# A change to a kernel

A Trainium2 kernel in raw Bass. Each change is traced through the code before it is run; then its result is given, and at the end why.

## The inputs

From the reference program:

~~~python
D_MODEL = 1024
BATCH = 1
SEQ = 1024
DEPTH = 1
RET_HEADS = 4
RET_DK = 128
RET_DV = 128
RET_CHUNK = 128
RET_W = RET_HEADS * RET_DK
RET_VW = RET_HEADS * RET_DV
ATT_Q_HEADS = 8
ATT_KV_HEADS = 2
ATT_HD = 64
ATT_QW = ATT_Q_HEADS * ATT_HD
ATT_KVW = ATT_KV_HEADS * ATT_HD
WINDOW = 128
ATT_BLOCK = 128
ROPE_THETA = 10000.0
D_FF = 2752
EPS = 1e-6
IN_SIZES = (RET_W, RET_W, RET_VW, RET_VW, ATT_QW, ATT_KVW, ATT_KVW, D_MODEL, D_MODEL)
IN_COLS = sum(IN_SIZES)
IN_SPLITS = tuple(int(v) for v in np.cumsum(IN_SIZES)[:-1])
kernel_name = "hybrid_retention_swa_macaron_block"
_drawn_inputs = setup_inputs
def setup_inputs(seed: int = 0) -> dict:
    key = jax.random.key(seed)
    ks = jax.random.split(key, 20)
    def w(k, shape, fan_in):
        return jax.random.normal(k, shape, jnp.float32) * (fan_in ** -0.5)
    def gain(k, n):
        return 1.0 + 0.02 * jax.random.normal(k, (DEPTH, n), jnp.float32)
    base_decay = np.log(-np.log(1.0 - 2.0 ** (-5.0 - np.arange(RET_HEADS)))).astype(np.float32)
    x = jax.random.normal(ks[0], (BATCH, SEQ, D_MODEL), jnp.float32)
    return {
        "x": x,
        "norm_ffn1": gain(ks[1], D_MODEL),
        "ffn1_w_in": w(ks[2], (DEPTH, D_MODEL, 2 * D_FF), D_MODEL),
        "ffn1_w_out": w(ks[3], (DEPTH, D_FF, D_MODEL), D_FF),
        "norm_mix": gain(ks[4], D_MODEL),
        "w_in": w(ks[5], (DEPTH, D_MODEL, IN_COLS), D_MODEL),
        "ret_decay_fwd": jnp.asarray(base_decay)[None] + 0.05 * jax.random.normal(ks[6], (DEPTH, RET_HEADS), jnp.float32),
        "ret_decay_bwd": jnp.asarray(base_decay)[None] + 0.05 * jax.random.normal(ks[7], (DEPTH, RET_HEADS), jnp.float32),
        "ret_gn_gain": gain(ks[8], RET_VW),
        "w_ret_out": w(ks[9], (DEPTH, RET_VW, D_MODEL), RET_VW),
        "att_sink": 0.5 * jax.random.normal(ks[10], (DEPTH, ATT_Q_HEADS), jnp.float32),
        "w_att_out": w(ks[11], (DEPTH, ATT_QW, D_MODEL), ATT_QW),
        "w_out": w(ks[12], (DEPTH, D_MODEL, D_MODEL), D_MODEL),
        "norm_ffn2": gain(ks[13], D_MODEL),
        "ffn2_w_in": w(ks[14], (DEPTH, D_MODEL, 2 * D_FF), D_MODEL),
        "ffn2_w_out": w(ks[15], (DEPTH, D_FF, D_MODEL), D_FF),
        "norm_final": 1.0 + 0.02 * jax.random.normal(ks[16], (D_MODEL,), jnp.float32),
    }
def setup_inputs(seed=0):
    import zlib
    import numpy as np
    out = dict(_drawn_inputs(seed))
    spreads = {}
    factors = {'norm_ffn1': 5.513,
     'norm_mix': 4.344,
     'ret_gn_gain': 24.035,
     'att_sink': 8.0,
     'norm_ffn2': 20.06,
     'norm_final': 8.167}
    for name, (base, spread) in spreads.items():
        noise = np.random.default_rng([zlib.crc32(name.encode()), seed]).standard_normal(out[name].shape)
        drawn = base * np.exp(spread * noise) if base else spread * noise
        out[name] = __import__('jax').numpy.asarray(drawn.astype(out[name].dtype))
    for name, factor in factors.items():
        out[name] = (out[name] * factor).astype(out[name].dtype)
    return out
~~~

## The kernel

This version passes the check below. Parts that the changes do not touch are left out, as marked.

~~~python
from contextlib import ExitStack
import numpy as np
import concourse.bass as bass
from concourse import mybir
F32 = mybir.dt.float32
F32R = mybir.dt.float32r
BF16 = mybir.dt.bfloat16
ALU = mybir.AluOpType
ACT = mybir.ActivationFunctionType
AX = mybir.AxisListType
P = 128
TOK = 1024
HALF = 512
D = 1024
KT = D // P
# ... lines 16 to 19 left out
CH = 8
QA = 4
GRP = 4
EPS = 1e-6
DK_SCALE = 128 ** -0.5
HD_SCALE = 64 ** -0.5
BIG = -1e30
SEED = 1
BANK_OF = (0, 1, 0, 2, 0, 2, 0)
OPENS = (True, True, False, True, False, False, False)
NPROD = 7
T1, T2, T3, T4 = range(4)
NP = FB
NQ = (FB + 1) // 2
MO = (0, 1, 2, 3)
MO_LAST = (0, 3, 1, 2)
CHUNKS = (((0, 1), (0, 1)), ((2, 3), (2, 3)), ((4, 5), (0, 1)), ((6, 7), (2, 3)), ((8, 9, 10), (0, 1, 2)))
LASTC = len(CHUNKS) - 1
DORDER = (MO, MO, MO, MO, MO_LAST)
NS = 4 * len(CHUNKS)
# ... lines 40 to 45 stand in the diff
SQ_AT = (0, KT, 2 * KT - 2, 3 * KT - 2)
HALF_SQ = ((0, 1), (1, 1), (0, 0), (1, 0))
LAST_PRODUCTS = (0, 3, 2, 5, 4, 1, 6)
SPLITS = ([(0, r, False) for r in range(NPROD)] + [(1, r, False) for r in (0, 1, 2, 5, 4, 6, 3)]
          + [(c, r, False) for c in range(2, LASTC) for r in range(NPROD)] + [(LASTC, r, False) for r in range(6)]
          + [(LASTC, 0, True), (LASTC, 1, True), (LASTC, 6, False)] + [(LASTC, r, True) for r in range(2, NPROD)])
U_TAIL1 = 0
U_RET = 1
RET_UNITS = 6
U_ATT = U_RET + RH * RET_UNITS
U_GATE = U_ATT + QA + 2
U_MERGE = U_GATE + KT
U_OUT = U_MERGE + KT
U_TAIL2 = U_OUT + KT
KB = 1024
AT_X = 16512
AT_AHI = AT_X + 32 * KB
AT_ALO = AT_AHI + 32 * KB
# ... lines 64 to 73 left out
AT_RSTD = AT_W + 42 * KB
AT_MATS = AT_RSTD + 4 * KB
AT_SMALL = AT_MATS + 2 * 512
def block_program(nc, xT, wstream, win, wout, wodd, mats, grids, cols, params, rope, band, outT, x_spill, gate_spill,
                  b_spill):
    with ExitStack() as ctx:
        at = nc.alloc_sbuf_tensor_at
        def sem(name):
            return ctx.enter_context(nc.semaphore(name))
        ps = ctx.enter_context(nc.psum_tensor("ps", [P, 8, HALF], F32))
# ... lines 84 to 94 left out
        rstd = at("rstd", [P, TOK], F32, offset=AT_RSTD)
# ... lines 96 to 113 left out
        gain = [par[:, 8 * p:8 * p + 8] for p in range(4)]
# ... lines 115 to 145 left out
        L, R = slice(0, HALF), slice(HALF, TOK)
# ... lines 147 to 212 left out
        unit_done = sem("unit_done")
        evac = sem("evac")
        ahi_done, alo_done = sem("ahi_done"), sem("alo_done")
        bhi_done, blo_done = sem("bhi_done"), sem("blo_done")
        wa_loaded, wb_loaded = sem("wa_loaded"), sem("wb_loaded")
        comb1, hi1, lo1, prod1 = sem("comb1"), sem("hi1"), sem("lo1"), sem("prod1")
        traw, thi, tlo = sem("traw"), sem("thi"), sem("tlo")
        p1_copied, u2_copied, p5_copied = sem("p1_copied"), sem("u2_copied"), sem("p5_copied")
        c11_done, c12_done, c21_done, c22_done = sem("c11_done"), sem("c12_done"), sem("c21_done"), sem("c22_done")
        g2_scaled = sem("g2_scaled")
        silu1_done, silu2_done, sr1_done, sr2_done = sem("silu1_done"), sem("silu2_done"), sem("sr1_done"), sem("sr2_done")
        b1_done, b2_done = sem("b1_done"), sem("b2_done")
        tail_step, tail_b = sem("tail_step"), sem("tail_b")
        craw = sem("craw")
        b_stored = [sem(f"b_stored{r}") for r in range(NPROD)]
        raw_loaded = [sem(f"raw_loaded{r}") for r in range(NPROD)]
        khi, klo = sem("khi"), sem("klo")
# ... lines 230 to 235 stand in the diff
        sums_done, std_done, rinv_done = sem("sums_done"), sem("std_done"), sem("rinv_done")
        spread_done, rstd_done = sem("spread_done"), sem("rstd_done")
        prep_act, prep_dve = sem("prep_act"), sem("prep_dve")
        rope_ready, rot_term, rotated = sem("rope_ready"), sem("rot_term"), sem("rotated")
        att_term = sem("att_term")
        k_turned, k_nat, v_turned, v_nat = sem("k_turned"), sem("k_nat"), sem("v_turned"), sem("v_nat")
        q_decayed, scored, sc_done = sem("q_decayed"), sem("scored"), sem("sc_done")
        kvf_done, kvb_done, sf_done, sb_done = sem("kvf_done"), sem("kvb_done"), sem("sf_done"), sem("sb_done")
        g_silu, y_done, y_sb, cen_done = sem("g_silu"), sem("y_done"), sem("y_sb"), sem("cen_done")
        mat_ready, ylo_done, sqhi_done, sqlo_done = sem("mat_ready"), sem("ylo_done"), sem("sqhi_done"), sem("sqlo_done")
        ysq_done, var_done, ystd_done = sem("ysq_done"), sem("var_done"), sem("ystd_done")
        yinv_done, ynorm_done, yret_done = sem("yinv_done"), sem("ynorm_done"), sem("yret_done")
        pads, kmask_done, bands_loaded = sem("pads"), sem("kmask_done"), sem("bands_loaded")
        va_turned, va_nat = sem("va_turned"), sem("va_nat")
        qs_done, vs_done = sem("qs_done"), sem("vs_done")
        half_done, half_evac = sem("half_done"), sem("half_evac")
        s_done, banded, max_done = sem("s_done"), sem("banded"), sem("max_done")
# ... lines 253 to 257 left out
        out_done = sem("out_done")
# ... lines 259 to 271 left out
        def of_pair(J, scale, off):
            i, c = J
            return scale * c + off if i is None else (2 * scale) * i + (scale * c + off)
        def of_tiles(Q, scale, off):
            i, c = Q
            return scale * c + off if i is None else scale * i + (scale * c + off)
# ... lines 278 to 290 left out
        def moving(t, a, r, ks):
            k4 = slice(ks.start + K4, ks.stop + K4)
            return (a[:, ks, L], a[:, k4, L], t[:, T2, ks, :], t[:, T1, ks, :], t[:, T3, ks, :], a[:, k4, R],
                    t[:, T4, ks, :])[r]
        def slots(c, late=False):
            ks = CHUNKS[c][1]
            return slice(2, 3) if late else slice(ks[0], ks[0] + 2)
# ... lines 298 to 359 left out
        def _(sp):
# ... lines 361 to 480 left out
            sp.wait_ge(wlo_done, U_RET + 1)
            load_w(U_RET + 1, 0)
            sp.wait_ge(prod2, NPROD * NS)
            load_w(U_RET + 2, 1)
            with sp.Fori(2, (U_OUT + 1) // 2) as i:
                for b in range(2):
                    load_w(2 * i + b, b)
            load_w(U_OUT + 1, 0)
            sp.wait_ge(blo_done, SEED + KT)
            sp.wait_ge(x_spilled, 16 * KT)
            for j, m in enumerate(XO):
                sp.wait_ge(x_back, 16 * (j + SEED))
                sp.dma_start(x[:, m, :], x_spill[m, :, :]).then_inc(x_back, 16)
                n = U_OUT + 2 + j
                if n <= U_TAIL2:
                    load_w(n, n % 2)
            sp.wait_ge(wlo_done, U_OUT + KT)
# ... lines 498 to 506 stand in the diff
        def _(pe):
            def k_step(out_banks, k, w3, mhi, mlo, r, first, final):
                wh, wl = w3
                for part, (w, mv) in enumerate(((wh, mhi), (wh, mlo), (wl, mhi))):
                    for half, bank in enumerate(out_banks):
                        if bank is not None:
                            mm = pe.matmul(ps[:, bank, :], w[0:r, k, :],
                                           mv[0:r, k, HALF * half:HALF * half + HALF],
                                           start=first and part == 0, stop=final and part == 2)
                return mm
            def pass3(out_banks, k_range, parity, mhi, mlo, rows=None, ready=None, between=None, read=None):
                last = None
                w3 = (w_hi[:, parity, :, :], w_lo[:, parity, :, :])
                for k in k_range:
                    if ready is not None:
                        ready(k)
                    r = P if rows is None or k != k_range[-1] else rows
# ... lines 524 to 537 left out
            def of_rstd(t):
                return rstd[:, P * t:P * t + P]
            def sums_of_half(bank, h):
                pe.wait_ge(acc_done, ACC_AT[3] + (ADDS if h == 1 else ADDS + 2))
                column_sums(bank, 0, of_rstd, range(4 * h, 4 * h + 4)).then_inc(sums_done, 1)
# ... lines 543 to 545 left out
            def spread(nth, bank, chunks=range(CH)):
                pe.wait_ge(rinv_done, nth)
                for t in chunks:
                    mm = pe.matmul(ps[:, bank + t // 4, P * (t % 4):P * (t % 4) + P], rinv[:, t:t + 1].to_broadcast([P, P]),
                                   ident, start=True, stop=True)
                mm.then_inc(spread_done, 1)
            def product(bank, r, ks, w3, opens, ready=None):
                wh, wl = w3
                for n, k in enumerate(ks):
                    if ready is not None:
                        ready(n)
                    one = slice(k, k + 1)
                    mhi, mlo = (flat(moving(t, a, r, one)) for t, a in ((t_hi, a_hi), (t_lo, a_lo)))
                    for part, (w, mv) in enumerate(((wh, mhi), (wh, mlo), (wl, mhi))):
                        mm = pe.matmul(ps[:, bank, :], w(n), mv, start=opens and n == 0 and part == 0,
                                       stop=n == len(ks) - 1 and part == 2, skip_group_check=True)
# ... lines 562 to 567 left out
            def product1(J, set_at, r, ready=None, ks=range(K4)):
# ... lines 569 to 571 left out
                elif r == 2:
                    pe.wait_ge(lo1, of_pair(J, 4, 2))
                    pe.wait_ge(p1_copied, of_pair(J, 1, 1))
                elif r == 4:
                    pe.wait_ge(lo1, of_pair(J, 4, 3))
                    pe.wait_ge(u2_copied, of_pair(J, 1, 1))
                elif r == 5:
                    pe.wait_ge(p5_copied, of_pair(J, 1, 1))
                elif r == 6:
# ... lines 581 to 586 left out
                for r in range(NPROD):
                    product1(J, set_at, r)
            def pair_out(f, s):
                b, S, c = s % 2, NS * f + s, s // 4
                set_at = 3 * (1 - b)
                for r in products_of(s):
                    if r == 0:
                        pe.wait_ge(lo2_done, 2 * S + 1)
                        if s < 2:
                            pe.wait_ge(c21_done, NP * f + NP - 1 + s)
                        else:
                            pe.wait_ge(xacc, NPROD * (S - 1))
                    elif r == (5 if s == NS - 1 else 4):
                        pe.wait_ge(lo2_done, 2 * S + 2)
                    if r == 3 and s == 1:
                        pe.wait_ge(b2_done, NP * (f + 1))
                    if r == 2:
                        pe.wait_ge(xacc, read_count(f, s, 1))
# ... lines 605 to 610 stand in the diff
            def first_rows(g):
                pe.wait_ge(sq_done, 4 * g + 4)
                for half in range(2):
                    for j in range(4):
                        mm = pe.matmul(ps[32 * j:32 * j + 32, 3 + half, :], one_col.to_broadcast([P, 32]),
                                       sq1[4 * g + j][:, half, :], start=g == 0, stop=g == 1)
                mm.then_inc(sq_summed, 1)
            def first_sums():
                pe.wait_ge(rows_copied, 1)
                column_sums(5, 0, of_rstd).then_inc(first_total, 1)
            def first_steps():
                tw = (tw_hi, tw_lo)
                for k in range(K4):
                    pe.wait_ge(alo_done, 2 * k + 1)
                    if k == 0:
                        pe.wait_ge(wlo_done, U_TAIL1 + 1)
                    k_step((6, 7), k, tw, a_hi, a_lo, P, k == 0, False)
                    pe.wait_ge(alo_done, 2 * k + 2)
# ... lines 629 to 633 left out
                    for r in range(2):
                        wh, wl = weights1(r)
                        one = slice(k, k + 1)
                        mhi, mlo = (flat(moving(t, a, r, one)) for t, a in ((t_hi, a_hi), (t_lo, a_lo)))
                        for part, (w, mv) in enumerate(((wh, mhi), (wh, mlo), (wl, mhi))):
                            mm = pe.matmul(ps[:, r, :], w(k), mv, start=k == 0 and part == 0,
                                           stop=k == K4 - 1 and part == 2, skip_group_check=True)
# ... lines 641 to 647 left out
            def ffn(f):
# ... lines 649 to 651 left out
                else:
# ... lines 653 to 655 left out
                    for j, k in enumerate(XO):
# ... lines 657 to 665 left out
                if f == 1:
                    spread(3, 3)
                product1(J0, 0, 4, t_at + 3)
                product1(J0, 0, 5)
                if f == 0:
                    spread(1, 3)
                product1(J0, 0, 6, t_at + 4)
                pe.wait_ge(rstd_done, 2 * f + 1)
# ... lines 674 to 687 left out
            def two_pass(bank, exact, mhi, mlo):
                for part, moving in enumerate((mhi, mlo)):
                    for half in range(2):
                        mm = pe.matmul(ps[:, bank + half, :], exact, moving[:, HALF * half:HALF * half + HALF],
                                       start=part == 0, stop=part == 1)
# ... lines 693 to 696 left out
            def retention_head(h, between=None):
# ... lines 698 to 723 left out
                for c in range(CH):
                    s = slice(P * c, P * c + P)
# ... lines 726 to 740 left out
            retention_head(0, lambda k: spread(2, 6) if k == 0 else None)
# ... lines 742 to 747 left out
            def scores(i, kv):
                for a in range(GRP):
                    rows = slice(64 * (a % 2), 64 * (a % 2) + 64)
# ... lines 751 to 765 left out
            def value_part(bank, kv, j):
                mine = slice(64 * kv, 64 * kv + 64)
# ... lines 768 to 817 left out
            def last_block(k):
                if k == 1:
                    for j in range(3):
                        turn_p(CH - 1, 1, j)
                elif k == 2:
                    last_values()
            pe.wait_ge(vs_done, CH)
            pe.wait_ge(half_evac, CH + SEED)
            pe.wait_ge(exp_done, 2 * CH - 1 + (1 + SEED))
            merge_unit(0, 0, lambda k: pe.wait_ge(alo_done, y_at + k + 1), last_block)
            merge_unit(0, 1)
            with pe.Fori(1, KT // 2) as i:
                for b in range(2):
                    merge_unit(i, b)
            m_at = SEED
            with pe.Fori(0, KT // 2) as i:
                for b in range(2):
                    n = U_OUT + b
# ... lines 836 to 842 stand in the diff
        @block.scalar
        def _(act):
            def settle():
                act.nop(nofuse=True)
            def split(n, parity, src=None):
                act.wait_ge(w_loaded[parity], 8 * n + (0 if parity == 0 else 24))
                act.wait_ge(unit_done, n - 1)
                act.activation(w_hi[:, parity, :, :], stage[:, parity if src is None else src, :, :], ACT.Copy
                               ).then_inc(whi_done, 1)
            def high(p, m):
                act.activation(a_hi[:, m, :], x[:, m, :], ACT.Copy, scale=gain[p][:, m:m + 1]).then_inc(ahi_done, 1)
            def root(total, to=slice(0, CH), copies=1):
                act.activation(std[:, to], total, ACT.Sqrt, bias=eps_col, scale=1.0 / (copies * D)).then_inc(std_done, 1)
            def spread_out(nth, bank):
                act.wait_ge(spread_done, nth)
                act.activation(rstd[:, :], slot(bank), ACT.Copy).then_inc(rstd_done, 1)
            def decay_tables():
                act.activation(lg[:, :], decay_in, ACT.Exp).then_inc(prep_act, 1)
                act.wait_ge(grid_loaded, 16)
                act.wait_ge(prep_dve, 1)
                act.activation(kdec[:, 0:4], lg[:, 0:4], ACT.Exp, scale=col[:, 1:2]).then_inc(prep_act, 1)
                act.activation(kdec[:, 4:8], lg[:, 4:8], ACT.Exp, scale=col[:, 0:1]).then_inc(prep_act, 1)
                act.activation(gchunk[:, :], lg[:, :], ACT.Exp, scale=float(P)).then_inc(prep_act, 1)
                for h in range(RH):
                    act.activation(rowf[:, h, :], grid[:, 2, :], ACT.Exp, scale=lg[:, h:h + 1]).then_inc(prep_act, 1)
                    act.activation(rowb[:, h, :], grid[:, 3, :], ACT.Exp, scale=lg[:, 4 + h:5 + h]).then_inc(prep_act, 1)
                act.wait_ge(prep_dve, 1 + 2 * RH)
                act.activation(dmat[:, :, :], dmat[:, :, :], ACT.Exp).then_inc(prep_act, 1)
            def high1(g):
                lo, hi = GROUP1[g]
                act.activation(slots1(hi_a, hi_b, lo, hi), staged(lo, hi), ACT.Copy).then_inc(hi1, 1)
# ... lines 874 to 887 left out
            def t_high(f, t, count):
                act.wait_ge(traw, 20 * f + count)
                src = {T1: x[:, 0:K4, L], T2: x[:, K4:KT, R], T3: x[:, 0:K4, R], T4: x[:, K4:KT, L]}[t]
                act.activation(t_hi[:, t, :, :], src, ACT.Copy).then_inc(thi, 1)
            def silu_first(J):
                act.wait_ge(c21_done, of_pair(J, 1, 0))
                act.activation(gb[:, L], gb[:, L], ACT.Silu).then_inc(silu1_done, 1)
            def silu_second(J):
                act.wait_ge(g2_scaled, of_pair(J, 1, 1))
                act.activation(gb[:, R], gb[:, R], ACT.Silu).then_inc(silu2_done, 1)
            def copy_p1(J, set_at, to=None):
                act.wait_ge(prod1, of_pair(J, NPROD, 1))
                need(act, c11_done, of_pair(J, 1, 0))
                act.activation(tmp[:, :] if to is None else to, ps[:, set_at, :], ACT.Copy).then_inc(p1_copied, 1)
            def copy_u2(J, set_at, to=None):
                act.wait_ge(prod1, of_pair(J, NPROD, 3))
                need(act, b2_done, of_pair(J, 1, 0))
                act.activation(ub[:, R] if to is None else to, ps[:, set_at, :], ACT.Copy).then_inc(u2_copied, 1)
            def copy_p5(J, set_at):
                act.wait_ge(prod1, of_pair(J, NPROD, 4))
                act.activation(gb[:, R], ps[:, set_at + 2, :], ACT.Copy).then_inc(p5_copied, 1)
# ... lines 909 to 915 left out
            def high2(f, s, groups=(0, 1)):
# ... lines 917 to 921 left out
                elif s == 1:
# ... lines 923 to 925 left out
                for g in groups:
                    lo, hi = ((0, 4), (4, NPROD))[g]
                    for n, (k0, k1, *src) in enumerate(parts):
                        act.wait_ge(comb2, sums_before(f, s) + 4 * n + 3 + g)
                        h = act.activation(hi2[b][:, lo:hi, k0:k1, :], src[g], ACT.Copy)
                    h.then_inc(hi2_done, 1)
            def combo_high(f, c, r, late=False):
# ... lines 933 to 936 left out
                h = act.activation(moving(t_hi, a_hi, r, ks), f32(moving(t_lo, a_lo, r, ks)), ACT.Copy)
                bank = raw_bank(c, r, late)
                if bank is not None:
                    if bank == 0:
                        act.wait_ge(c21_done, NP * (f + 1))
                    elif c > 0:
                        before = IN_PSUM[IN_PSUM.index((c, 4 if r == 5 else r, late)) - 1]
                        act.wait_ge(klo, nth_split(f, *before))
                    h = act.activation(raw_in_psum(c, r, late), f32(moving(t_lo, a_lo, r, ks)), ACT.Copy)
# ... lines 946 to 978 left out
            def square2(f, t):
                m = XL[t]
# ... lines 981 to 985 left out
                act.activation(sq2[t % 4], two(x[:, m, :]), ACT.Square).then_inc(sq_done, 1)
            def half_square(f, n):
                u, h = HALF_SQ[n]
                m = XL[KT - 2 + u]
                act.wait_ge(xacc, NPROD * (NS * f + NS - 1) + 4 + n)
                act.wait_ge(acc_done, ACC_AT[2 * f + 1] + 2 + u)
                act.activation(sq2[2 + u][:, h, :], x[:, m, (L, R)[h]], ACT.Square).then_inc(sq_half, 1)
# ... lines 993 to 996 left out
            def copy_products(f):
                act.wait_ge(klo, nth_split(f, 0, 5))
                act.wait_ge(b2_done, NP * (f + 1))
                act.activation(ps[:, 6, :], b22, ACT.Copy)
                act.wait_ge(b1_done, NP * (f + 1))
                act.activation(ps[:, 7, :], b21, ACT.Copy).then_inc(b_copied, 1)
            def ffn_out(f):
# ... lines 1004 to 1010 left out
                for s in range(2, NS - 1):
# ... lines 1012 to 1025 left out
                    elif s == 3:
                        stored_all()
                        load_w2(f, 4)
                        load_w2(f, 5)
                    elif s == NS - 4:
                        for r in range(2, NPROD):
                            combo_high(f, LASTC, r, late=True)
                        act.wait_ge(prod2, NPROD * (S0 + s))
                        load_w2(f, s + 2)
                    elif s < NS - 2:
                        act.wait_ge(lo2_done, 2 * (S0 + s + 1))
                        load_w2(f, s + 2)
                act.wait_ge(lo2_done, 2 * (S0 + NS - 1))
                for t in range(4):
                    square2(f, t)
                high2(f, NS - 1)
                if f == 0:
                    high(1, XK[0])
                    act.wait_ge(lo2_done, 2 * NS)
# ... lines 1045 to 1056 stand in the diff
                    root(ps[:, 6, 4:CH], slice(4, CH))
                else:
# ... lines 1059 to 1065 stand in the diff
                        high(1, XK[4 + n])
# ... lines 1067 to 1074 stand in the diff
                    act.wait_ge(comb1, 3)
                    high1(1)
                    act.wait_ge(sq_summed, 2)
                    act.activation(rstd[:, :], slot(3), ACT.Copy).then_inc(rows_copied, 1)
                    t_high(f, T2, 16)
                    t_high(f, T1, 16)
                    copy_p1(J0, 0, tmp0)
                    act.wait_ge(wlo_done, 1)
                    act.wait_ge(comb1, 4)
                    high1(2)
                    t_high(f, T3, 16)
                    act.wait_ge(first_total, 1)
                    root(ps[:, 5, 0:CH], copies=32)
                    high1(3)
                else:
                    act.wait_ge(wa_loaded, 16 * (NP + 1))
                    act.wait_ge(unit_done, U_TAIL2)
                    high1(0)
# ... lines 1093 to 1139 left out
            act.activation(tw_hi[:, :, :], stage[:, 1, :, :], ACT.Copy).then_inc(whi_done, 1)
            act.wait_ge(par_loaded, 16)
            for t, m in enumerate(XO):
                act.wait_ge(x_loaded[m], 16)
                high(0, m)
                act.activation(sq1[t], two(x[:, m, :]), ACT.Square).then_inc(sq_done, 1)
# ... lines 1146 to 1161 left out
            act.activation(mat_r[:, 1, :], center, ACT.Copy).then_inc(mat_ready, 1)
            spread_out(2, 6)
            def retention_head(h, last=False):
# ... lines 1165 to 1171 left out
                act.activation(k_f[:, :], slot(4), ACT.Copy, scale=span(kdec, h, 1))
                act.activation(k_b[:, :], slot(4), ACT.Copy, scale=span(kdec, h + 4, 1)).then_inc(k_nat, 1)
                ret_split(4)
                act.wait_ge(v_turned, h + 1)
                act.activation(v_n[:, :], slot(6), ACT.Copy).then_inc(v_nat, 1)
# ... lines 1177 to 1187 left out
                act.activation(y_hi[:, :], slot(6), ACT.Copy).then_inc(y_sb, 1)
# ... lines 1189 to 1195 left out
                act.activation(sq_hi[:, :], k_b[:, :], ACT.Copy).then_inc(sqhi_done, 1)
                ret_split(7)
                act.wait_ge(var_done, h + 1)
                act.activation(k_f[:, :], slot(6), ACT.Sqrt, bias=eps_col, scale=1.0 / P).then_inc(ystd_done, 1)
# ... lines 1200 to 1207 left out
            def exps(i, kv):
                act.wait_ge(bias_done, 2 * i + (kv + 1))
                for a in range(GRP):
                    act.activation(pr[kv][:, a, :], ps[:, 2 + a, 0:3 * P], ACT.Exp, bias=negm[:, a:a + 1],
                                   scale=HD_SCALE, accum_out=rsum[:, a:a + 1])
                act.activation(esnk[:, :], snk[:, :], ACT.Exp).then_inc(exp_done, 1)
            def evac_pT(i, kv, after=None):
                for j in range(3):
                    act.wait_ge(p_turned, 6 * i + (3 * kv + j + 1 + SEED))
                    act.activation(pT[kv][:, j, :], ps[:, 6 + (3 * kv + j) % 2, :], ACT.Copy).then_inc(pT_done, 1)
                    if after is not None:
                        after(j)
            def ret_high(t):
                act.wait_ge(gate_read, t + 1)
                act.activation(a_hi[:, t, :], y_ret[:, t, :], ACT.Copy).then_inc(ahi_done, 1)
# ... lines 1223 to 1226 left out
            def output(i, bank=6):
                act.wait_ge(pv_done, i + (1 + SEED))
                settle()
                act.activation(y_att[:, :, bass.ds(i * P, P)], ps[:, bank, :].rearrange("p (a n) -> p a n", a=QA),
                               ACT.Copy).then_inc(yatt_done, 1)
            def attention_block(i, n, b, before, after=None):
# ... lines 1233 to 1235 left out
                else:
                    act.wait_ge(va_turned, 1)
                    act.activation(vpad[:, 1:1 + CH, :].rearrange("p a n -> p (a n)"), slot(6), ACT.Copy).then_inc(va_nat, 1)
# ... lines 1239 to 1253 left out
            early, late = slice(0, TOK - P), slice(TOK - P, TOK)
            def att_high(t):
                act.activation(a_hi[:, RH + t, early], y_att[:, t, early], ACT.Copy).then_inc(att_hi, 1)
# ... lines 1257 to 1265 left out
            act.activation(a_hi[:, RH:2 * RH, late], ps[:, 0, :].rearrange("p (a n) -> p a n", a=QA), ACT.Copy
# ... lines 1267 to 1272 left out
            def merge_step(i, b, last=False):
# ... lines 1274 to 1279 left out
                act.activation(tile(b_hi, 2 * i + b), merged[:, :], ACT.Copy).then_inc(bhi_done, 1)
# ... lines 1281 to 1290 left out
            for j, m in enumerate(XO):
# ... lines 1292 to 1297 left out
                act.activation((gs, sg)[j % 2][:, :], x[:, m, :], ACT.Square).then_inc(sq_done, 1)
            ffn(1)
        @block.vector
        def _(dve):
            def recip(nth, to=slice(0, CH)):
                dve.wait_ge(std_done, nth)
                dve.reciprocal(rinv[:, to], std[:, to]).then_inc(rinv_done, 1)
            def a_low_half(p, m, t, h):
                part = (L, R)[h]
                dve.wait_ge(ahi_done, t + 1)
                low = dve.scalar_tensor_tensor(out=a_lo[:, m, part], in0=x[:, m, part], scalar=gain[p][:, m:m + 1],
                                               in1=f32(a_hi[:, m, part]), op0=ALU.mult, op1=ALU.subtract)
                if h == 1:
                    low.then_inc(alo_done, 1)
            def a_low(p, m, t):
                dve.wait_ge(ahi_done, t + 1)
                dve.scalar_tensor_tensor(out=a_lo[:, m, :], in0=x[:, m, :], scalar=gain[p][:, m:m + 1],
# ... lines 1315 to 1329 left out
            def t_raw(f, k, which, after):
                g, ng = gain[2 * f], neg_gain[:, f, k:k + 1]
# ... lines 1332 to 1335 left out
                if which == 0:
                    dve.tensor_scalar(x[:, k, R], x[:, k, R], g[:, k:k + 1], None, ALU.mult).then_inc(traw, 1)
                    return
                out, first, by, second, op = {
                    T1 + 1: (x[:, k, L], x[:, k, L], ng, x[:, k, R], ALU.add),
                    T2 + 1: (x[:, k4, R], x[:, k4, R], g4, x[:, k, L], ALU.subtract),
                    T3 + 1: (x[:, k, R], x[:, k4, R], g4, x[:, k, R], ALU.subtract),
                    T4 + 1: (x[:, k4, L], x[:, k4, L], g4, x[:, k4, R], ALU.subtract)}[which]
                dve.scalar_tensor_tensor(out=out, in0=first, scalar=by, in1=second, op0=ALU.mult, op1=op).then_inc(traw, 1)
            def t_low(f, t, nth):
                src = {T1: x[:, 0:K4, L], T2: x[:, K4:KT, R], T3: x[:, 0:K4, R], T4: x[:, K4:KT, L]}[t]
# ... lines 1347 to 1364 left out
            def c11(J, set_at, part=None):
# ... lines 1366 to 1368 left out
                dve.tensor_tensor(ub[:, L], ps[:, set_at + 1, :], tmp[:, :] if part is None else part, ALU.add
                                  ).then_inc(c11_done, 1)
            def c22(J, set_at):
                dve.wait_ge(prod1, of_pair(J, NPROD, 5))
                dve.wait_ge(p5_copied, of_pair(J, 1, 1))
                dve.tensor_tensor(gb[:, R], ps[:, set_at, :], gb[:, R], ALU.add).then_inc(c22_done, 1)
            def c12(J, set_at, part=None, to=None):
                dve.wait_ge(prod1, of_pair(J, NPROD, 6))
                dve.wait_ge(u2_copied, of_pair(J, 1, 1))
                dve.tensor_tensor(ub[:, R] if to is None else to, ps[:, set_at + 2, :], ub[:, R] if part is None else part,
                                  ALU.add).then_inc(c12_done, 1)
            def c21(J, set_at):
                dve.wait_ge(prod1, of_pair(J, NPROD, 7))
                dve.tensor_tensor(gb[:, L], ps[:, set_at, :], rstd[:, L], ALU.mult).then_inc(c21_done, 1)
            def product_left(J, to, Q):
# ... lines 1384 to 1387 left out
                dve.tensor_tensor(b11 if to == 0 else b21, ub[:, L], gb[:, L], ALU.mult).then_inc(b1_done, 1)
            def product_right(J, to, Q, up=None):
# ... lines 1390 to 1394 left out
                dve.tensor_tensor(b12 if to == 0 else b22, ub[:, R] if up is None else up, gb[:, R], ALU.mult).then_inc(b2_done, 1)
# ... lines 1396 to 1431 left out
            def add_read(f, s, n, bank, m, part):
# ... lines 1433 to 1435 left out
                dve.scalar_tensor_tensor(out=x[:, m, part], in0=ps[:, bank, :], scalar=0.5, in1=x[:, m, part],
                                         op0=ALU.mult, op1=ALU.add).then_inc(xacc, 1)
            def reads(f, s, extra):
# ... lines 1439 to 1443 left out
                place = {1: (0, m, L), 2: (1, m, L), 3: (0, m, R), 4: (2, m + K4, R), 5: (0, m + K4, R), 6: (2, m, R),
                         7: (0, m + K4, L)}
                for n in reads_of(s):
                    bk, j, part = place[n]
                    add_read(f, s, n, bank + bk, j, part)
                    extra(n)
            def add_squares(f, k):
                n = ACC_AT[2 * f + 1] + k
                dve.wait_ge(sq_done, SQ_AT[2 * f + 1] + k + 2)
                if k == 0:
                    dve.tensor_tensor(two(rstd[:, :]), sq2[0], sq2[1], ALU.add).then_inc(acc_done, 1)
                else:
                    dve.wait_ge(acc_done, n)
                    dve.tensor_tensor(two(rstd[:, :]), two(rstd[:, :]), sq2[(k + 1) % 4], ALU.add).then_inc(acc_done, 1)
            def add_half(f, n):
                u, h = HALF_SQ[n]
                part = (L, R)[h]
                dve.wait_ge(sq_half, 4 * f + n + 1)
                dve.wait_ge(acc_done, ACC_AT[2 * f + 1] + 5 + n)
                dve.tensor_tensor(rstd[:, part], rstd[:, part], sq2[2 + u][:, h, :], ALU.add).then_inc(acc_done, 1)
            def add_tile(f, u):
# ... lines 1465 to 1467 left out
                dve.tensor_tensor(two(rstd[:, :]), two(rstd[:, :]), sq2[2 + u], ALU.add).then_inc(acc_done, 1)
# ... lines 1469 to 1479 left out
            def ffn_out(f):
                J, Q = (None, NP * f + NP - 1), (None, NQ * f + NQ - 1)
                for s in range(NS):
                    def extra(n):
                        if s == 0:
                            if n in (1, 3, 5):
                                combo_low(f, 0, {1: 4, 3: 5, 5: 6}[n])
                            elif n == 2:
                                product_right(J, 1, Q, ps[:, 2, :])
                            elif n == 7:
                                product_left(J, 1, Q)
                        if s == 1 and n == 5:
                            dve.wait_ge(b_copied, f + 1)
                            second_combo(Q, ps[:, 6, :])
                        if s == 1 and n == 6:
                            third_combo(Q, ps[:, 7, :])
                        if n in split_at(s):
                            combo_low(f, s // 4 + 1, split_at(s)[n])
                        for r in late_split_at(s).get(n, ()):
                            combo_low(f, LASTC, r, late=True)
                        if s == NS - 3 and n == 6:
                            add_squares(f, 0)
                        elif s == NS - 2 and n in (1, 7):
                            add_squares(f, 1 if n == 1 else 2)
                        elif s == NS - 1 and n in (1, 4):
                            add_squares(f, 3 if n == 1 else 4)
                        if f == 0 and s == NS - 2 and n >= 4:
                            a_low_half(1, XK[(n - 4) // 2], KT + (n - 4) // 2, n % 2)
# ... lines 1508 to 1524 stand in the diff
                if f == 0:
                    low1(J0, 1)
                    t_low(f, T2, 1)
                    t_low(f, T1, 2)
                    low1(J0, 2)
                    t_low(f, T3, 3)
                    for k in range(K4):
                        t_raw(f, k, T4 + 1, 16)
                    low1(J0, 3)
                    recip(1)
                    c22(J0, 0)
                    low1(nxt, 0)
                    t_low(f, T4, 4)
                else:
                    t_low(f, T2, 1)
                    low1(J0, 1)
                    t_low(f, T1, 2)
                    t_low(f, T3, 3)
                    low1(J0, 2)
                    recip(3)
# ... lines 1545 to 1552 left out
                dve.wait_ge(rstd_done, 2 * f + 1)
# ... lines 1554 to 1560 left out
                dve.tensor_tensor(tail_in, ps[:, 6:8, :], two(rstd[:, :]), ALU.mult).then_inc(evac, 1)
# ... lines 1562 to 1587 left out
            for f in range(2):
                dve.tensor_scalar(neg_gain[:, f, :], gain[2 * f][:, 0:K4], -1.0, None, ALU.mult).then_inc(neg_done, 1)
            dve.wait_ge(neg_done, 2)
            for t, m in enumerate(XO):
                a_low(0, m, t)
                if t % 2 == 1:
# ... lines 1594 to 1598 left out
                    dve.wait_ge(sq_done, t + 1)
# ... lines 1600 to 1603 left out
            def scale_rope(k):
                dve.wait_ge(rope_loaded, 32 * (k + 1))
                dve.tensor_tensor(cosr[:, :], cosr[:, :], rstd[:, :], ALU.mult).then_inc(rope_ready, 1)
                dve.tensor_tensor(sinr[:, :], sinr[:, :], rstd[:, :], ALU.mult).then_inc(rope_ready, 1)
# ... lines 1608 to 1615 left out
            def rotate_heads(n, bank, term, even, j):
                dve.wait_ge(unit_done, n + 1)
                for r in (32, 0, 96, 64):
                    to, of = slice(r ^ 32, (r ^ 32) + 32), slice(r, r + 32)
# ... lines 1620 to 1623 left out
            def scaled(n, bank, out):
                dve.wait_ge(unit_done, n + 1)
                dve.tensor_tensor(out, slot(bank), rstd[:, :], ALU.mult).then_inc(evac, 1)
            decay_tables()
            recip(2)
            dve.wait_ge(rstd_done, 2)
# ... lines 1630 to 1634 left out
            def retention_head(h, last=False):
# ... lines 1636 to 1660 left out
                for k, c in enumerate(range(CH - 2, -1, -1)):
# ... lines 1662 to 1714 left out
            for kv in range(2):
                of = slice(64 * kv, 64 * kv + 64)
                for to in (slice(0, 64), slice(64, P)):
# ... lines 1718 to 1721 left out
            def maxima(i, kv):
                c0 = 2 * i + kv
                dve.wait_ge(s_done, c0 + (1 + SEED))
                for side, s in enumerate((ps[:, 2:6, 0:P], ps[:, 2:6, 2 * P:3 * P])):
# ... lines 1726 to 1749 left out
            def attention_block(i, n, b, stored_gates, last=False):
# ... lines 1751 to 1754 left out
                dve.tensor_tensor(raw[:, 0:HALF], ps[:, 0, :], rstd[:, 0:HALF], ALU.mult).then_inc(half_evac, 1)
# ... lines 1756 to 1762 left out
                dve.tensor_tensor(raw[:, HALF:TOK], ps[:, 1, :], rstd[:, HALF:TOK], ALU.mult).then_inc(evac, 1)
# ... lines 1764 to 1774 left out
            early, late = slice(0, TOK - P), slice(TOK - P, TOK)
# ... lines 1776 to 1781 left out
            dve.memset(rstd[:, :], 0.0).then_inc(acc_zero, 1)
# ... lines 1783 to 1798 left out
            for j, m in enumerate(XO):
                n = U_OUT + j
                dve.wait_ge(x_back, 16 * (j + 1 + SEED))
                dve.wait_ge(unit_done, n + 1)
                dve.tensor_tensor(x[:, m, :], slot(4 + 2 * (n % 2)), x[:, m, :], ALU.add).then_inc(evac, 1)
                a_low(2, m, 3 * KT + j)
                if j % 2 == 1:
                    k = j // 2
                    if k == K4 - 1:
                        low1((None, NP), 0)
                    dve.wait_ge(sq_done, SQ_AT[2] + j + 1)
                    dve.wait_ge(x_spilled, 16 * (KT + j + 1))
                    dve.wait_ge(alo_done, 3 * KT + j + 1)
                    for which, after in ((0, 0), (T1 + 1, 1), (T3 + 1, 2), (T2 + 1, 3), (T4 + 1, 4)):
                        t_raw(1, k, which, 5 * k + after if after else 0)
            weight_sums((None, NP))
            ffn(1)
            def scale_half(m, part, bank):
# ... lines 1817 to 1828 stand in the diff
            def split(n, parity):
                pool.wait_ge(whi_done, n + 1)
                pool.tensor_tensor(w_lo[:, parity, :, :], stage[:, parity, :, :], f32(w_hi[:, parity, :, :]),
                                   ALU.subtract).then_inc(wlo_done, 1)
            def accumulate(p, t, src):
                n = ACC_AT[p] + t
                pool.wait_ge(sq_done, SQ_AT[p] + t + 1)
                need(pool, acc_done, n)
                pool.tensor_tensor(two(rstd[:, :]), two(rstd[:, :]), src, ALU.add).then_inc(acc_done, 1)
            def scale_first(J):
                pool.wait_ge(silu1_done, of_pair(J, 1, 1))
                pool.tensor_tensor(gb[:, L], gb[:, L], rstd[:, L], ALU.mult).then_inc(sr1_done, 1)
            def scale_second(J):
                pool.wait_ge(c22_done, of_pair(J, 1, 1))
                pool.tensor_tensor(gb[:, R], gb[:, R], rstd[:, R], ALU.mult).then_inc(g2_scaled, 1)
                pool.wait_ge(silu2_done, of_pair(J, 1, 1))
                pool.tensor_tensor(gb[:, R], gb[:, R], rstd[:, R], ALU.mult).then_inc(sr2_done, 1)
            def first_combo(Q):
# ... lines 1847 to 1870 left out
            def weight_sums2(f, s):
                pool.wait_ge(w2_loaded[s % 2], weights_in(f, s))
                for n, (k0, k1, g0, g1) in enumerate(raw_weights(s)):
# ... lines 1874 to 1882 left out
            def low2(f, s, g):
# ... lines 1884 to 1889 left out
                elif s == 1 and g == 0:
# ... lines 1891 to 1896 left out
            def ffn(f):
# ... lines 1898 to 1900 left out
                pool.wait_ge(rstd_done, 2 * f + 1)
# ... lines 1902 to 1953 left out
            with pool.Fori(0, CH // 2) as it:
                for b in range(2):
                    i = 2 * it + b
                    n = 2 * it + (U_GATE + b)
                    pool.wait_ge(s_done, 2 * i + SEED)
                    pool.wait_ge(rotated, 2 * RH + QA)
                    pool.tensor_copy(qs[:, :, :], q_a[:, :, bass.ds(i * P, P)]).then_inc(qs_done, 1)
                    split(n + 1, (U_GATE + b + 1) % 2)
                    pool.wait_ge(pv_done, i + SEED)
                    pool.wait_ge(va_nat, 1)
                    pool.wait_ge(pads, 4)
                    pool.tensor_copy(vs[:, 0, :, :], vpad[:, bass.ds(i, 3), 0:64])
                    pool.tensor_copy(vs[:, 1, :, :], vpad[:, bass.ds(i, 3), 64:128]).then_inc(vs_done, 1)
            with pool.Fori(0, KT // 2) as i:
                for b in range(2):
                    split(2 * i + (U_MERGE + b + 1), (U_MERGE + b + 1) % 2)
            pool.wait_ge(acc_zero, 1)
            for j in range(KT):
# ... lines 1972 to 1977 stand in the diff
    mats = np.stack([np.eye(P), np.eye(P) - 1.0 / P], axis=1).astype(np.float32)
    grids = np.stack([np.maximum(rel, 0), np.maximum(-rel, 0), np.broadcast_to(n + 1, (P, P)),
                      np.broadcast_to(P - n, (P, P))], axis=1).astype(np.float32)
    cols = np.stack([p, P - 1 - p, np.full(P, EPS), np.ones(P)], axis=1).astype(np.float32)
    pos = np.arange(TOK, dtype=np.float32)
    rope = []
    for half in (64, 32):
        sign = np.where(p % (2 * half) < half, 1.0, -1.0)[:, None]
        inv = (np.float32(10000.0) ** (-np.arange(half, dtype=np.float32) / np.float32(half))).astype(np.float32)
        ang = (pos[None, :] * inv[p % half][:, None]).astype(np.float32)
        rope += [np.cos(ang), np.sin(ang) * sign]
    rope = np.stack(rope).astype(np.float32)
    left = np.where(rel >= 0, 0.0, BIG)
    right = np.where(rel <= 0, 0.0, BIG)
    out = np.full((P, P), BIG)
    band = np.stack([np.concatenate([out] + [left] * (CH - 1), axis=1),
                     np.concatenate([right] * (CH - 1) + [out], axis=1)], axis=1).astype(mybir.dt.np(BF16))
    return mats, grids, cols, rope, band
# ... lines 1996 to 2054 left out
~~~

## The check

Each version is built for the chip and then run in the instruction-level simulator with its race detector on. The run must end, and the outputs must be finite and agree with the reference within bounds. A version can fail by a data race, a semaphore race, a deadlock, NaN or inf, wrong values, a read of memory that it has not written, or a refusal by the build. The simulator fills memory that was never written with NaN and refuses most reads of bytes that still belong to an earlier tile.

## Change 1, to the kernel above

~~~diff
--- before.py
+++ after.py
@@ -40,6 +40,8 @@
 NSPLIT = NPROD * (len(CHUNKS) + 1)
 XO = (0, 4, 1, 5, 2, 6, 3, 7)
 XL = (0, 4, 3, 7, 1, 5, 2, 6)
+OUT_POOL = XL[:2]
+OUT_DVE = XL[2:]
 XK = (7, 3, 0, 1, 4, 5, 2, 6)
 ADDS = KT - 1
 ACC_AT = (0, 0, ADDS, ADDS + KT)
@@ -230,6 +232,7 @@
         b_copied = sem("b_copied")
         w2_loaded = [sem("w2_loaded0"), sem("w2_loaded1")]
         comb2, hi2_done, lo2_done, prod2, xacc = sem("comb2"), sem("hi2_done"), sem("lo2_done"), sem("prod2"), sem("xacc")
+        gain_done, pool_out = sem("gain_done"), sem("pool_out")
         acc_zero, sq_done, acc_done, sq_summed = sem("acc_zero"), sem("sq_done"), sem("acc_done"), sem("sq_summed")
         rows_copied, first_total = sem("rows_copied"), sem("first_total")
         neg_done, sq_half = sem("neg_done"), sem("sq_half")
@@ -498,9 +501,12 @@
             load_wa(NP)
             load_wb(NP)
             ffn(1)
-            for h, part in ((1, R), (0, L)):
-                for m in range(KT):
-                    sp.wait_ge(out_done, KT * (1 - h) + m + 1)
+            for h, part in enumerate((R, L)):
+                for j, m in enumerate(OUT_DVE + OUT_POOL):
+                    if j < len(OUT_DVE):
+                        sp.wait_ge(out_done, len(OUT_DVE) * h + j + 1)
+                    else:
+                        sp.wait_ge(pool_out, len(OUT_POOL) * h + j - len(OUT_DVE) + 1)
                     sp.dma_start(outT[m, :, part], x[:, m, part]).then_inc(stored, 16)
             sp.wait_ge(stored, 32 * KT)
         @block.tensor
@@ -605,6 +611,8 @@
                     elif r >= 4:
                         pe.wait_ge(xacc, read_count(f, s, r - 1))
                     def ready(n):
+                        if f == 1 and s == NS - 1 and r == 6 and n == 1:
+                            sums_of_half(6, 1)
                         if s % 4 == 0 and n != 1:
                             pe.wait_ge(klo, nth_split(f, c, r, late=n == 2))
                     product(set_at + BANK_OF[r], r, CHUNKS[c][1], weights2(b, r), OPENS[r], ready).then_inc(prod2, 1)
@@ -836,7 +844,6 @@
                     unit(2 * i + n, n % 2, 4 + 2 * (n % 2), b_hi, b_lo,
                          (lambda k: pe.wait_ge(blo_done, m_at + k + 1)) if b == 0 else None)
             ffn(1)
-            sums_of_half(6, 1)
             spread(4, 4, range(4, CH))
             sums_of_half(6, 0)
             spread(5, 4, range(4))
@@ -1045,12 +1052,16 @@
                     high(1, XK[1])
                 for t in range(4, 6):
                     square2(f, t)
+                if f == 1:
+                    act.wait_ge(sq_done, SQ_AT[3] + 2)
+                    for m in OUT_POOL:
+                        act.activation(x[:, m, :], x[:, m, :], ACT.Copy, scale=gain[3][:, m:m + 1]).then_inc(gain_done, 1)
                 if f == 0:
                     act.wait_ge(prod2, end - NPROD + 1)
                     for j in range(2, 4):
                         high(1, XK[j])
                     split(U_RET, 1, 0)
-                for n in range(2 if f == 0 else 3):
+                for n in range(2):
                     half_square(f, n)
                 if f == 1:
                     act.wait_ge(sums_done, 3)
@@ -1059,7 +1070,7 @@
                     act.wait_ge(prod2, end - 1)
                     for j in range(4, 6):
                         high(1, XK[j])
-                for n in range(2 if f == 0 else 3, 4):
+                for n in range(2, 4):
                     half_square(f, n)
                     if f == 0:
                         spill(XL[4 + n])
@@ -1067,8 +1078,12 @@
                 if f == 0:
                     act.dma_start(grid[:, :, :], grids).then_inc(grid_loaded, 16)
                 else:
+                    act.wait_ge(spread_done, 4)
+                    act.activation(rstd[:, R], ps[:, 5, :], ACT.Copy).then_inc(rstd_done, 1)
                     act.wait_ge(sums_done, 4)
                     root(ps[:, 6, 0:4], slice(0, 4))
+                    act.wait_ge(spread_done, 5)
+                    act.activation(rstd[:, L], ps[:, 4, :], ACT.Copy).then_inc(rstd_done, 1)
             def ffn(f):
                 J0 = (None, NP * f)
                 if f == 0:
@@ -1508,17 +1523,17 @@
                         if f == 0 and s == NS - 1 and n in (3, 6, 5, 2):
                             j, h = {3: (2, 0), 6: (2, 1), 5: (3, 0), 2: (3, 1)}[n]
                             a_low_half(1, XK[j], KT + j, h)
-                        if f == 1 and s == NS - 1 and n in (5, 2, 7):
-                            add_half(f, {5: 0, 2: 1, 7: 2}[n])
+                        if f == 1 and s == NS - 1 and n in (6, 5):
+                            add_half(f, 0 if n == 6 else 1)
+                        elif f == 1 and s == NS - 1 and n == 2:
+                            recip(4, slice(4, CH))
+                            add_half(f, 2)
                     reads(f, s, extra)
                 if f == 0:
                     for j in range(4, KT):
                         a_low(1, XK[j], KT + j)
                     for u in range(2):
                         add_tile(f, u)
-                else:
-                    recip(4, slice(4, CH))
-                    add_half(f, 3)
             def ffn(f):
                 J0, Q0 = (None, NP * f), (None, NQ * f)
                 nxt = (None, NP * f + 1)
@@ -1817,12 +1832,14 @@
                 dve.scalar_tensor_tensor(out=x[:, m, part], in0=x[:, m, part], scalar=gain[3][:, m:m + 1], in1=ps[:, bank, :],
                                          op0=ALU.mult, op1=ALU.mult).then_inc(out_done, 1)
             dve.wait_ge(spread_done, 4)
-            for m in range(KT):
+            for j, m in enumerate(OUT_DVE):
                 scale_half(m, R, 5)
-                if m == 2:
+                if j == 0:
+                    add_half(1, 3)
+                if j == 3:
                     recip(5, slice(0, 4))
             dve.wait_ge(spread_done, 5)
-            for m in range(KT):
+            for m in OUT_DVE:
                 scale_half(m, L, 4)
         @block.gpsimd
         def _(pool):
@@ -1972,6 +1989,11 @@
                 split(U_OUT + j + 1, (U_OUT + j + 1) % 2)
                 accumulate(2, j, two((gs, sg)[j % 2][:, :]))
             ffn(1)
+            pool.wait_ge(gain_done, len(OUT_POOL))
+            for h, part in enumerate((R, L)):
+                pool.wait_ge(rstd_done, 4 + h)
+                for m in OUT_POOL:
+                    pool.tensor_tensor(x[:, m, part], x[:, m, part], rstd[:, part], ALU.mult).then_inc(pool_out, 1)
 def _tables():
     p, n = np.arange(P), np.arange(P)
     rel = (n[None, :] - p[:, None]).astype(np.float32)
~~~

### Trace

1. Hunks in order.
 - Constants: `OUT_POOL = XL[:2]` = (0, 4); `OUT_DVE = XL[2:]` = (3, 7, 1, 5, 2, 6).
 - Semaphores `gain_done` and `pool_out` are added.
 - SP: stores follow `OUT_DVE + OUT_POOL` and wait on `out_done` or `pool_out`.
 - PE: `sums_of_half(6, 1)` moves from after `ffn(1)` into `ready` of the last step, r = 6, n = 1 (bank 6, `rstd`, `sums_done`).
 - ACT: gain is applied to x tiles 0 and 4; half squares split 2 + 2; PSUM banks 5 and 4 are copied to `rstd[:, R]` and `rstd[:, L]` with `rstd_done`.
 - DVE: `add_half` calls and `recip(4)` move; the final scaling covers six tiles.
 - Pool: multiplies tiles 0 and 4 by `rstd`, incrementing `pool_out`.

2. Counts first. NS = 20, ADDS = 7, ACC_AT = (0, 0, 7, 15), SQ_AT = (0, 8, 14, 22). For f = 1, `add_squares` k = 0..4 bring `acc_done` to 16..20. `add_half` n = 0..3 bring it to 21..24, each waiting for 15 + 5 + n = 20..23. `sums_of_half` waits for 22 (h = 1) and 24 (h = 0). HALF_SQ gives n = 0, 1 the right half of tiles 2 and 6, and n = 2, 3 the left half. So 22 means the right sum is complete.

3. Can PE's wait inside the last product close a cycle? Step 19 has b = 1, `set_at = 0`, m = 2, with products (0, 3, 2, 5, 4, 1, 6). The body of `reads_of` is left out. The shared banks (r = 0, 2, 4, 6 in bank 0; 3, 5 in bank 2; 1 in bank 1) and the place table fit the read order 1, 4, 3, 6, 5, 2, 7. Read 6 is xacc base+4 and finishes tile 2 R; read 5 is base+5 and finishes tile 6 R; read 2 is base+6; read 7 is base+7. These match `half_square`'s `+ 4 + n`.
 At PE's stop, the six products before r = 6 are issued with their increments. DVE does read 6 and `add_half(0)`, waiting for `sq_half` 5; ACT needs only base+4. It then does read 5 and `add_half(1)`, waiting for `sq_half` 6; ACT needs base+5. `acc_done` reaches 22 with nothing from r = 6. PE is released.

4. DVE after read 2: `recip(4, slice(4, CH))` waits for `std_done` 4, which comes from ACT's root after `act.wait_ge(sums_done, 3)`, given by PE in step 3. Then `add_half(f, 2)` waits for `sq_half` 7, whose ACT side needs base+6. Read 2's `then_inc(xacc, 1)` precedes `extra(n)`, so it is present. Read 7 then needs r = 6, which PE finishes unaided. This chain has no loop.

5. Does DVE reach `add_half(0)` with its prerequisites met? ACT first runs `square2` 4 and 5, then the gain copies, whose wait is `SQ_AT[3] + 2` = 24. Squares so far: 8 + 6 + 8 = 22, plus t = 0, 1 gives 24. `add_squares` k = 4 sits at n = 4, before read 6, and waits for 22 + 6 = 28, the sixth square. `add_half` at n = 6 finds `acc_done` 20.
 Buffers: `half_square` into `sq2[2 + u]` waits for 17 or 18, reached by k = 1 and k = 2, which are the readers of `sq2[2]` and `sq2[3]`.

6. Does the column sum inside an open accumulation hurt it? Product r = 6 accumulates in bank 0; the sums go to bank 6. Per the Trainium skill's PSUM page, `first_mm` clears only the bank that holds the output, so bank 0 keeps its bits. Bank 6 held raw operands and `b22`. Their consumers are DVE splits and combinations, and PE has waited on `klo` in step 16 with `late=n == 2`; `acc_done` 22 comes later still from DVE. `column_sums` itself is left out but its call is unchanged.

7. Bank 6's second use: `sums_of_half(6, 0)` follows `spread(4, ...)`, which waits for `rinv_done` 4, hence for ACT's root over columns 4..7. That closes ACT's read against PE's next write. Bank 5, written by spread 4, was last used in step 18; DVE read it before `recip(4)`, whose completion PE waits for.

8. ACT's gain write to x tiles 0 and 4: the readers are `square2(0)` and `square2(1)`, finished at `sq_done` 24. The last writers are DVE's xacc for m = 0 in step 16 (`MO_LAST` starts at 0); the waits inside `square2` are left out, but it reads both whole tiles. Reads in steps 17 to 19 touch 3/7, 1/5 and 2/6 only. `high2` in step 19 writes `hi2` from the raw weights of that step. No overlap appears.

9. `rstd` overwrite. ACT writes `rstd[:, R]` after `spread_done` 4; PE's sums over R precede that spread, and matmuls complete in order. DVE's only later `rstd` access is `add_half(1, 3)`, part L, which is disjoint. ACT writes L after `spread_done` 5, issued after the h = 0 sums, which waited for 24. `rstd_done` was 3, since f = 1 waits for 2f + 1; the new increments give 4 and 5, and Pool waits for `4 + h`. Pool may still read R while ACT writes L: disjoint columns.

10. The tail chain. DVE waits for `spread_done` 4, scales tile 3 R, then `add_half(1, 3)` waits for `sq_half` 8. ACT issued `half_square(3)` before its own `spread_done` 4 wait, needing base+7, already given. `acc_done` 24 releases PE, then `sums_done` 4, root (`std_done` 5), and `recip(5)` at j = 3. ACT stands at `spread_done` 4 before root, and that spread needs only `recip(4)`. No cycle. `rinv[:, 0:4]` is disjoint from the columns spread 4 read.
 Does scaling x race with the half squares? Tile 2 R and 6 R squares are consumed by DVE before; tile 6 L is scaled only after spread 5. DVE's own writes to these parts come back to it through `sq_half` or `sq_done`.

11. Stores. R: `out_done` 1..6, `pool_out` 1..2; L: 7..12 and 3..4. DVE and Pool increment in the same tile order. Sixteen DMAs give 256 = 32·KT. Tiles 0 and 4 become x·gain·rstd, the same formula as `scale_half`. Pool's `tensor_tensor` has only SBUF operands. ACT's scale is a [P, 1] gain column, as in `high`.

12. One new access pair stays open. On `spread_done` 4, ACT runs `act.activation(rstd[:, R], ps[:, 5, :], ...)` while DVE runs `scale_half(m, R, 5)` on the same bank; bank 4 repeats this after 5. The PSUM page counts two engines reading one bank and quadrant at once as a collision. No semaphore orders them. The bytes are only read, so a race detector built on conflicting accesses sees no hazard, and the simulated values are unaffected. Whether this detector treats read against read as a bank conflict is not shown by the printed lines.

13. Weighing: counts, waits, buffer reuse and arithmetic all close. The only way to fail in sight is the concurrent reading of banks 5 and 4 by ACT and DVE, which would be reported as B. Apart from it, the riskiest access is ACT's overwrite of `rstd[:, R]`, closed by `act.wait_ge(spread_done, 4)` behind PE's earlier sums. The forecast is a pass, with a real reserve for the bank reads.

Verdict before the run: it passes the check (chance of passing: 69 in 100).

### Result

The version failed with a data race.

~~~text
PsumBankConflict: PSUM bank conflict (core 0): Activation READ(ps) and the earlier DVE READ(ps) both use PSUM bank 5, partitions 0-31, and nothing orders them: the earlier instruction is DVE instruction #1464 and engine Activation is only synchronized with DVE instructions through #1463.
Prior Instruction I-10821 : DVE TensorScalarPtr wait:S[spread_done]>=4 out=[dt.float32@x_49_set+3584:[[8192, 128], [1, 512]]] in=[dt.float32@x_49_set+3584:[[8192, 128], [1, 512]], dt.float32@par_61_set+27:[[52, 128], [1, 1]], dt.float32@ps_set+2560:[[4096, 128], [1, 512]]] op0=AluOpType.mult reverse0=False op1=AluOpType.mult reverse1=False apply_transpose=False is_tensor_scalar_addr=False is_scalar_tensor_tensor=True is_tensor_tensor_scan=False negate_second_output=False  update:S[out_done]++1
Current Instruction I-8424 : ACT Activation wait:S[spread_done]>=4 out=[dt.float32@rstd_59_set+512:[[1024, 128], [1, 512]]] in=[dt.float32@ps_set+2560:[[4096, 128], [1, 512]], 0, 1, 0] func=ActivationFunctionType.Copy  update:S[rstd_done]++1
~~~

## Trying a fix

Step 12 found this: the later line is ACT's Copy from bank 5 under spread_done 4, the prior one DVE's scale_half read, #1464, and ACT knows DVE only through #1463. Making DVE wait for rstd_done 4, and 5 for bank 4, orders both pairs.

~~~diff
--- before.py
+++ after.py
@@ -1832,5 +1832,5 @@
                 dve.scalar_tensor_tensor(out=x[:, m, part], in0=x[:, m, part], scalar=gain[3][:, m:m + 1], in1=ps[:, bank, :],
                                          op0=ALU.mult, op1=ALU.mult).then_inc(out_done, 1)
-            dve.wait_ge(spread_done, 4)
+            dve.wait_ge(rstd_done, 4)
             for j, m in enumerate(OUT_DVE):
                 scale_half(m, R, 5)
@@ -1839,5 +1839,5 @@
                 if j == 3:
                     recip(5, slice(0, 4))
-            dve.wait_ge(spread_done, 5)
+            dve.wait_ge(rstd_done, 5)
             for m in OUT_DVE:
                 scale_half(m, L, 4)
~~~

Each count of rstd_done follows ACT's copy, itself behind the matching spread, so DVE reads banks 5 and 4 after both PE and ACT. ACT's first copy needs only recip(4) and half square 3, both before DVE's new wait. The second needs add_half(1, 3) and recip(5), both inside DVE's first loop, before its second wait. No cycle follows. The remaining risk is a later conflict among Pool's reads of rstd, x and the stores. Chance of passing: 86 in 100.

The patched version passed the check.

The run confirms that waiting for `rstd_done` 4 and 5 in place of `spread_done` 4 and 5 satisfies the check; the patched version was not run on a chip. The patch cures the fault, because ACT's copy of each bank ends before DVE's first scaling from it. DVE gives up starting beside that copy, and the split of the tiles over DVE and Pool stays. Neither hunk was run alone, so the bank 4 one rests on the code.

## Why change 1 failed

The rule that decides the case stands in the Trainium skill's PSUM page: accesses of two engines to one bank and quadrant have to be kept apart, reads against reads included. In the kernel before the change DVE alone read banks 5 and 4 after those spreads, so a wait on PE's count was enough.

On a chip the harm comes when the reads overlap: the page reports `PSUM_COLLISION` with status 1004 and mostly wrong data in colliding readers, a ScalarE read with a VectorE read included.

The trace in hindsight. Step 12 found the pair and the missing order, and then discounted it: "The bytes are only read, so a race detector built on conflicting accesses sees no hazard". That took a bank conflict for a byte hazard without a source, although the page cited in the same step counts read against read as a collision. With both engines released by `spread_done` 4, this settled the case before the run.

Step 13 then made the doubt a reserve and forecast a pass. The bank 4 pair that step 12 also named is a second instance; the patched version orders it with DVE's wait for `rstd_done` 5. Steps 4 and 10, on the chains that release PE, ACT and DVE, hold against the printed lines.

To carry over. When a change adds a PSUM access on a second engine, a read included, check that it is ordered with every access, read or write, by another engine in that bank and quadrant. Waiting on the same producer count orders neither reader with the other.
